# A change to a kernel

A Trainium2 kernel in raw Bass. Each change is traced through the code before it is run; then its result is given, and at the end why.

## The inputs

From the reference program:

~~~python
D_MODEL = 2048
BATCH = 1
SEQ = 256
DEPTH = 2
GRID_W = 64
N_MIXERS = 2
HEAD_DIM = 128
A_HEADS = 16
A_KV_HEADS = 4
ROPE_THETA = 10000.0
A_Q_BLOCK = 128
A_QKV_WIDTH = (A_HEADS + 2 * A_KV_HEADS) * HEAD_DIM
B_GROUPS = ((128, 1), (512, 4), (2048, 16))
B_HEADS_PER_GROUP = 8
B_Q_BLOCK = 64
B_WIDTH = len(B_GROUPS) * B_HEADS_PER_GROUP * HEAD_DIM
B_QKV_WIDTH = 3 * B_WIDTH
REL_BUCKETS = 32
REL_MAX_DISTANCE = 1024
D_FF = 5632
CONV_WIDTH = 3
EPS = 1e-6
NEG_INF = -1e30
N_A_LAYERS = (DEPTH + 1) // 2
N_B_LAYERS = DEPTH // 2
N_MIXERS_2 = 4
GROUP_WIDTH = D_MODEL // N_MIXERS_2
MIX_WIDTH = N_MIXERS_2 * GROUP_WIDTH
N_HEADS = GROUP_WIDTH // HEAD_DIM
Q_BLOCK = 128
RMS_EPS = 1e-6
NEG_INF_2 = -1e30
CMP_LEN = 32
CMP_STRIDE = 16
CMP_HIDDEN = HEAD_DIM
SEL_LEN = 64
SEL_TOPN = 16
WINDOW = 512
FORCED_BONUS = 1e6
MLA_Q_RANK = 384
MLA_KV_RANK = 128
MLA_NOPE = 128
MLA_ROPE = 64
MLA_V = 128
IN_WIDTH = sum(width for _, width in IN_SPLITS)
_drawn_inputs = setup_inputs
def setup_inputs(seed=0):
    out = dict(first_inputs(seed))
    for name, value in second_inputs(seed + 1).items():
        if name != "x":
            out[name + "_2"] = value
    return out
def setup_inputs(seed=0):
    import zlib
    import numpy as np
    out = dict(_drawn_inputs(seed))
    spreads = {}
    factors = {'a_q_gain': 8.0,
     'a_k_gain': 8.0,
     'mix_norm': 6.259,
     'conv_b': 3.063,
     'post_norm_g_2': 2.674,
     'nsa_cmp_pos_k_2': 55.004,
     'nsa_cmp_pos_v_2': 7.559,
     'mla_q_norm_g_2': 8.0,
     'mla_kv_norm_g_2': 8.0}
    for name, (base, spread) in spreads.items():
        noise = np.random.default_rng([zlib.crc32(name.encode()), seed]).standard_normal(out[name].shape)
        drawn = base * np.exp(spread * noise) if base else spread * noise
        out[name] = jnp.asarray(drawn.astype(out[name].dtype))
    for name, factor in factors.items():
        out[name] = (out[name] * factor).astype(out[name].dtype)
    return out
~~~

## The kernel

This version passes the check below. Parts that the changes do not touch are left out, as marked.

~~~python
from contextlib import ExitStack
import concourse.bass as bass
import numpy as np
from concourse import mybir
F32 = mybir.dt.float32
F32R = mybir.dt.float32r
ALU = mybir.AluOpType
ACT = mybir.ActivationFunctionType
AX_X = mybir.AxisListType.X
P = 128
TB = 2
S = TB * P
D = 2048
KT = D // P
FF = 5632
FFC = FF // P
EPS = 1e-6
NEG = -1e30
UNIT = 2048
RAW = 4
SPLIT = 2
AHEAD = 2
A_HEADS, A_KV = 16, 4
B_HEADS, B_GROUPS = 8, 3
H2 = 4
N_CMP = (S - 32) // 16 + 1
SKEW = P * (2 * S + 1)
FFN_PARTS = (16, 16, 12)
GAIN_MIX, GAIN_FFN, GAIN_PRE = 0, 2 * KT, 4 * KT
PARTS = (("sb", 2048, (512,) * 4), ("nsa", 1804, (452, 452, 450, 450)),
         ("fox", 2052, (412, 410, 410, 410, 410)), ("mla", 1088, (364, 364, 360)))
IN_WIDTH = sum(p[1] for p in PARTS)
def weight_units(w):
    units = []
    def rows(m, k0, nk, c0, nc_):
        return m[k0 * P:(k0 + nk) * P, c0:c0 + nc_].rearrange("(k p) n -> p k n", p=P)
    def by_column_group(m, k0, nk, widths):
        c0 = 0
        for wd in widths:
            for k in range(0, nk, 4):
                units.append(rows(m, k0 + k, 4, c0, wd))
            c0 += wd
    def ffn(layer):
        done = 0
        for part in FFN_PARTS:
            for j in range(part // 2):
# ... lines 47 to 53 stand in the diff
    ffn(0)
    for half in range(2):
        for pair in range(2):
            for g in range(B_GROUPS):
                for kind in range(3):
                    c0 = ((g * 3 + kind) * B_HEADS + half * 4 + pair * 2) * P
                    for k in (0, 8):
                        units.append(rows(w["b_w_qkv"][0], k, 8, c0, 256))
        for cg in range(4):
            for g in range(B_GROUPS):
                units.append(rows(w["b_w_o"][0], g * B_HEADS + half * 4, 4, cg * 512, 512))
    ffn(1)
    for layer in range(2):
        c0 = 0
        for _, width, cgs in PARTS:
            by_column_group(w["w_in_2"][layer][:, c0:c0 + width], 0, KT, cgs)
            c0 += width
        by_column_group(w["w_out_2"][layer], 0, KT, (512,) * 4)
    return units
class Core:
    pass
def make_core(nc, w, ctx):
    c = Core()
    c.nc, c.w = nc, w
    c.units = weight_units(w)
    c.u0 = 0
    c.stages = 0
    c.sems = ExitStack()
    def sb(name, shape, dt=F32):
        return ctx.enter_context(nc.sbuf_tensor(name, shape, dt))
    c.bank = [ctx.enter_context(nc.psum_tensor(f"bank{i}", [P, 512], F32)) for i in range(8)]
    c.raw = [sb(f"raw{i}", [P, UNIT]) for i in range(RAW)]
    c.high = [sb(f"high{i}", [P, UNIT], F32R) for i in range(SPLIT)]
    c.low = [sb(f"low{i}", [P, UNIT], F32R) for i in range(SPLIT)]
    c.x = sb("x", [P, TB, D])
    c.hh = sb("h_high", [P, KT, S], F32R)
    c.hl = sb("h_low", [P, KT, S], F32R)
    c.yh = sb("y_high", [P, KT, S], F32R)
    c.yl = sb("y_low", [P, KT, S], F32R)
    c.ident = sb("ident", [P, P])
    c.causal = sb("causal", [P, TB, S])
    c.gain = sb("gain", [P, 6 * KT])
    c.eps = sb("eps", [P, 1])
    c.conv_all = sb("conv", [P, 2 * 4 * 2 * FFC])
    c.conv = [c.conv_all[:, i * 8 * FFC:(i + 1) * 8 * FFC].rearrange("p (a k) -> p a k", a=4) for i in range(2)]
    c.small = [sb(f"small{i}", [P, 68]) for i in range(2)]
    c.arrived = [ctx.enter_context(nc.semaphore(f"w_arrived{i}")) for i in range(RAW)]
    c.w_high = ctx.enter_context(nc.semaphore("w_high"))
    c.w_low = ctx.enter_context(nc.semaphore("w_low"))
    c.preloaded = ctx.enter_context(nc.semaphore("preloaded"))
    c.n_preloads = 0
    c.skewed = ctx.enter_context(nc.semaphore("bias_skewed"))
    c.w_used = ctx.enter_context(nc.semaphore("w_used"))
    return c
def load_unit(c, sp, u, i=0, per=0, src=None):
    if src is None:
        if u >= len(c.units):
            return
        src = c.units[u]
    k, n = src.shape[1], src.shape[2]
    if u >= RAW:
        sp.wait_ge(c.w_low, u - RAW + 1 + i * per)
    dst = c.raw[u % RAW][:, 0:k * n].rearrange("p (k n) -> p k n", k=k)
    sp.dma_start(dst, src).then_inc(c.arrived[u % RAW], 16)
def split_high(c, act, u, i=0, per=0):
    if u >= len(c.units):
        return
    act.wait_ge(c.arrived[u % RAW], 16 * (u // RAW + 1) + i * (per // RAW * 16))
    if u >= SPLIT:
        act.wait_ge(c.w_used, u - SPLIT + 1 + i * per)
    n = c.units[u].shape[1] * c.units[u].shape[2]
    act.activation(c.high[u % SPLIT][:, 0:n], c.raw[u % RAW][:, 0:n], ACT.Copy).then_inc(c.w_high, 1)
def split_low(c, dve, u, i=0, per=0):
    if u >= len(c.units):
        return
    dve.wait_ge(c.w_high, u + 1 + i * per)
    n = c.units[u].shape[1] * c.units[u].shape[2]
    dve.tensor_tensor(c.low[u % SPLIT][:, 0:n], c.raw[u % RAW][:, 0:n],
                      c.high[u % SPLIT][:, 0:n].bitcast(F32), ALU.subtract).then_inc(c.w_low, 1)
def split_view(c, u):
    k, n = c.units[u].shape[1], c.units[u].shape[2]
    return [t[u % SPLIT][:, 0:k * n].rearrange("p (k n) -> p k n", k=k) for t in (c.high, c.low)]
# ... lines 136 to 138 left out
def three(pe, out, lh, ll, rh, rl, start, stop, skip=False):
    pe.matmul(out, lh, rh, start=start, stop=False, skip_group_check=skip)
    pe.matmul(out, lh, rl, start=False, stop=False, skip_group_check=skip)
    return pe.matmul(out, ll, rh, start=False, stop=stop, skip_group_check=skip)
# ... lines 143 to 149 left out
def stage(c):
# ... lines 151 to 153 left out
    def sb(name, shape, dt=F32):
        return st.enter_context(c.nc.sbuf_tensor(tag + name, shape, dt))
    before, c.sems = c.sems, ExitStack()
# ... lines 157 to 161 left out
    def sem(name):
        sems.append(c.sems.enter_context(c.nc.semaphore(tag + name)))
# ... lines 164 to 297 left out
        ins = pe.transpose(bank[0:wd, at:at + n], piece, c.ident[0:n, 0:n])
# ... lines 299 to 309 left out
        self.before, self.scalar, self.vector, self.jobs = None, {}, {}, {}
def token_product(c, lhs, n_groups, per_group, take, row=None, ahead=(), make_side=None):
    st, sb, sem = stage(c)
    u0 = c.u0
    n = n_groups * per_group
    with st:
        taken = sem("taken")
        row_loaded = sem("row_loaded") if row else None
        side = make_side(sb, sem, taken) if make_side else Side()
# ... lines 319 to 327 left out
        def take_group(dve, g):
            dve.wait_ge(c.w_used, u0 + (g + 1) * per_group)
            if row and g == 0:
                dve.wait_ge(row_loaded, 16)
            for t in range(TB):
                take(dve, g, c.bank[2 * (g % 2) + t], t).then_inc(taken, 1)
# ... lines 334 to 354 left out
                    split_high(c, act, u0 + j + AHEAD)
                if j % per_group == 0:
                    side_work(j // per_group - 1)
                take_jobs(group_before(j))
            side_work(n_groups - 1)
            for g in range(first_late, n_groups):
                take_jobs(g)
        @block.vector
        def _(dve):
            chain = Chain(dve, own)
            if side.before:
                side.before(chain)
            def side_work(g, i):
                if g in side.vector and 0 <= i < len(side.vector[g]):
                    if i == 0:
                        dve.wait_ge(taken, 2 * (g + 1))
                    side.vector[g][i](chain)
                left[g] = chain.n
            split_low(c, dve, u0 + 1)
            for j in range(n):
                if j < n - 1:
                    split_low(c, dve, u0 + j + AHEAD)
                side_work(j // per_group - 1, j % per_group - side.wait)
                if j % per_group == per_group - 1:
                    take_group(dve, j // per_group)
            for i in range(len(side.vector.get(n_groups - 1, ()))):
                side_work(n_groups - 1, i)
            left[n_groups - 1] = chain.n
        @block.tensor
        def _(pe):
            def transposes(group):
                for i, (g, job) in enumerate(jobs):
                    if g == group:
                        pe.wait_ge(taken, 2 * (g + 1))
                        if left[g]:
                            pe.wait_ge(own, left[g])
                        if i >= 4:
                            pe.wait_ge(cleared, i - 3)
                        transpose_job(c, pe, job, c.bank[4 + i % 4]).then_inc(turned, 1)
            for g in range(n_groups):
                if g >= 2:
                    pe.wait_ge(taken, 2 * (g - 1))
                for q in range(per_group):
                    u = u0 + g * per_group + q
                    transposes(group_before(g * per_group + q))
                    pe.wait_ge(c.w_low, u + 1)
                    wh, wl = split_view(c, u)
                    cols = wh.shape[2]
                    for t in range(TB):
                        out = c.bank[2 * (g % 2) + t][:, 0:cols]
                        for k in range(4):
                            ah, al = lhs(4 * q + k)
                            ins = three(pe, out, ah[:, t * P:(t + 1) * P], al[:, t * P:(t + 1) * P],
                                        wh[:, k, :], wl[:, k, :], q == 0 and k == 0, q == per_group - 1 and k == 3)
                    ins.then_inc(c.w_used, 1)
            for g in range(first_late, n_groups):
                transposes(g)
    c.u0 += n
def add_to_x(c):
    def take(dve, g, bank, t):
        cols = c.x[:, t, g * 512:(g + 1) * 512]
        return dve.tensor_tensor(cols, bank[:, :], cols, ALU.add)
    return take
def h_chunk(c):
    return lambda k: (c.hh[:, k, :], c.hl[:, k, :])
def y_chunk(c):
    return lambda k: (c.yh[:, k, :], c.yl[:, k, :])
def ffn(c, layer):
    norm_stage(c, GAIN_FFN + layer * KT)
    st, sb, sem = stage(c)
    with st:
        cv = sb("cv", [P, 2, 4, S])
        sg = sb("sg", [P, 2, 2, S])
        centred, conv, silu, gated, rounded, lowered, own, taken = (sem(x) for x in (
            "centred", "conv", "silu", "gated", "rounded", "lowered", "own", "taken"))
        block = st.enter_context(c.nc.Block())
        parts = []
        u = c.u0
        for part in FFN_PARTS:
            parts.append((u, (0 if not parts else parts[-1][1] + parts[-1][2]), part // 2, 4 * len(parts)))
# ... lines 435 to 440 stand in the diff
        @block.sync
        def _(sp):
            for u0, s0, slabs, _ in parts:
                for j in range(4):
                    load_unit(c, sp, u0 + j + RAW)
                with sp.Fori(0, slabs // 2 - 1) as i:
                    for j in range(4, 12):
                        load_unit(c, sp, u0 + j + RAW, i, 8, columns(i * 2 + (j // 4 + 1), (j % 4) // 2, (j % 2) * 8, s0))
                for j in range(4 * (slabs - 1), 6 * slabs):
                    load_unit(c, sp, u0 + j + RAW)
        @block.scalar
        def _(act):
            def centre(n0, s0, i=0):
                par = n0 % 2
                for q in range(4):
                    ch = (q // 2) * FFC + 2 * (s0 + n0) + q % 2
                    act.activation(cv[:, par, q, :], c.bank[2 * par + q // 2][:, (q % 2) * S:(q % 2 + 1) * S],
                                   ACT.Identity, bias=taps[:, 3, bass.ds(i * 2 + ch, 1)],
                                   scale=taps[:, 1, bass.ds(i * 2 + ch, 1)]).then_inc(centred, 1)
            def after(j, u0, s0, n0, i=0):
                if j == 1:
                    act.wait_ge(c.w_used, u0 + 4 * (n0 + 1) + i * 4)
                    centre(n0, s0, i)
                elif j == 2:
                    act.wait_ge(conv, s0 + n0 + 3 + i)
                    g = cv[:, n0 % 2, 0:2, :]
                    act.activation(g, g, ACT.Silu).then_inc(silu, 1)
                elif j == 3:
                    act.wait_ge(gated, s0 + n0 + 1 + i)
                    act.activation(c.yh[:, bass.ds(i * 2 + 2 * n0, 2), :], sg[:, n0 % 2, :, :], ACT.Copy).then_inc(rounded, 1)
            split_high(c, act, parts[0][0] + 1)
            for u0, s0, slabs, g0 in parts:
                for j in range(4):
                    split_high(c, act, u0 + j + AHEAD)
                with act.Fori(0, slabs - 2, 2) as i:
                    for s in (1, 2):
                        for j in range(4):
                            split_high(c, act, u0 + 4 * s + j + AHEAD, i, 4)
                            after(j, u0, s0, s - 1, i)
                for j in range(4):
                    split_high(c, act, u0 + 4 * (slabs - 1) + j + AHEAD)
                    after(j, u0, s0, slabs - 2)
                for j in range(2 * slabs):
                    after(j + 1, u0, s0, slabs - 1)
                    if u0 + 4 * slabs + j + AHEAD <= end:
                        split_high(c, act, u0 + 4 * slabs + j + AHEAD)
        @block.vector
        def _(dve):
            def after(j, u0, s0, n0, i=0):
                par = n0 % 2
                if j == 1:
                    dve.wait_ge(centred, 4 * (s0 + n0 + 1) + i * 4)
                    for tap, src, dst in ((0, slice(0, S - 1), slice(1, S)), (2, slice(1, S), slice(0, S - 1))):
                        for q in range(4):
                            ch = (q // 2) * FFC + 2 * (s0 + n0) + q % 2
                            v = c.bank[2 * par + q // 2][:, (q % 2) * S:(q % 2 + 1) * S]
                            out = cv[:, par, q, dst]
                            if tap:
                                dve.wait_ge(own, 4 * (s0 + n0) + q + 1 + i * 4)
                            ins = dve.scalar_tensor_tensor(out=out, in0=v[:, src], scalar=taps[:, tap, bass.ds(i * 2 + ch, 1)],
                                                           in1=out, op0=ALU.mult, op1=ALU.add)
                            if not tap:
                                ins.then_inc(own, 1)
                    ins.then_inc(conv, 1)
                elif j == 2:
                    dve.wait_ge(silu, s0 + n0 + 1 + i)
                    dve.tensor_tensor(sg[:, par, :, :], cv[:, par, 0:2, :], cv[:, par, 2:4, :], ALU.mult).then_inc(gated, 1)
                elif j == 3:
                    dve.wait_ge(rounded, s0 + n0 + 1 + i)
                    at = bass.ds(i * 2 + 2 * n0, 2)
# ... lines 511 to 518 stand in the diff
            last = None
            dve.sem_inc(conv, 2)
            split_low(c, dve, parts[0][0] + 1)
# ... lines 522 to 529 stand in the diff
                            split_low(c, dve, u0 + 4 * s + j + AHEAD, i, 4)
                            after(j, u0, s0, s - 1, i)
# ... lines 532 to 545 stand in the diff
            def slab(u0, s0, n0, i=0):
                par = n0 % 2
                pe.wait_ge(conv, s0 + n0 + 1 + i)
                for q in range(4):
                    u = u0 + 4 * n0 + q
                    pe.wait_ge(c.w_low, u + 1 + i * 4)
                    wh, wl = split_view(c, u)
                    for m in range(2):
                        out = c.bank[2 * par + q // 2][:, m * S:(m + 1) * S]
                        for k in range(8):
                            kt = (q % 2) * 8 + k
                            ins = three(pe, out, wh[:, k, m * P:(m + 1) * P], wl[:, k, m * P:(m + 1) * P],
                                        c.hh[:, kt, :], c.hl[:, kt, :],
                                        kt == 0 and m == 0, kt == 15 and m == 1, skip=True)
# ... lines 560 to 581 stand in the diff
                    for s in (1, 2):
                        slab(u0, s0, s, i)
                slab(u0, s0, slabs - 1)
                down(u0, s0, slabs, g0)
    c.u0 = u
def turn_stage(c, jobs):
    st, sb, sem = stage(c)
    with st:
        turned, taken = sem("turned"), sem("taken")
        block = st.enter_context(c.nc.Block())
        @block.tensor
        def _(pe):
            for j, job in enumerate(jobs):
                if j >= 8:
                    pe.wait_ge(taken, j - 7)
                transpose_job(c, pe, job, c.bank[j % 8]).then_inc(turned, 1)
        @block.scalar
        def _(act):
            for j, job in enumerate(jobs):
                act.wait_ge(turned, j + 1)
                take_job(act, job, c.bank[j % 8]).then_inc(taken, 1)
def head_pieces(p, t_cols, heads):
    return [p[:, t, t_cols + h * P:t_cols + (h + 1) * P] for h in heads for t in range(TB)]
def attention(c, units, joint=False):
    st, sb, sem = stage(c)
    ns = len(units[0]["segs"])
    nu = len(units)
    nout = ns if joint else 1
    ahead = 1 if ns == 1 else 0
    with st:
        prob = sb("prob", [P, 2, ns, TB, S])
        prob_t = sb("prob_t", [P, 2, ns, TB, S])
        top = sb("top", [P, 2, ns, TB])
        neg = sb("neg", [P, 2, ns, TB])
        tot = sb("tot", [P, 2, ns, TB])
        rec = sb("rec", [P, 2, ns, TB])
        out = sb("out", [P, nout, S])
        scored, masked, exped, weighted, turned, copied, valued, gated, rounded, lowered, joined, own = (sem(x) for x in (
            "scored", "masked", "exped", "weighted", "turned", "copied", "valued", "gated", "rounded", "lowered", "joined", "own"))
        block = st.enter_context(c.nc.Block())
        def s_bank(g):
            return c.bank[g % 3]
        def t_bank(g):
            return c.bank[3 + g % 2]
        def o_bank(n, s):
            return c.bank[5 + s] if joint else c.bank[5 + n % 2]
        @block.tensor
        def _(pe):
            def scores(n):
                for s, seg in enumerate(units[n]["segs"]):
                    g = n * ns + s
                    if g >= 3:
                        pe.wait_ge(masked, g - 2)
                    for qb in range(TB):
                        pairs = seg["score"](qb)
                        for i, (a, b) in enumerate(pairs):
                            ins = pe.matmul(s_bank(g)[:, qb * S:qb * S + seg["keys"]], a, b,
                                            start=i == 0, stop=i == len(pairs) - 1)
                    ins.then_inc(scored, 1)
            def turns(n):
                for s, seg in enumerate(units[n]["segs"]):
                    g = n * ns + s
                    pe.wait_ge(weighted, g + 1)
                    if g >= 2:
                        pe.wait_ge(copied, g - 1)
                    keys = seg["keys"]
                    for kb in range(max(1, keys // P)):
                        k = min(keys, P)
                        for qb in range(TB):
                            ins = pe.transpose(t_bank(g)[0:k, kb * S + qb * P:kb * S + (qb + 1) * P],
                                               prob[:, n % 2, s, qb, kb * P:kb * P + k], c.ident[:, :])
                    ins.then_inc(turned, 1)
            def values(n):
                for s, seg in enumerate(units[n]["segs"]):
                    pe.wait_ge(copied, n * ns + s + 1)
                    if s == 0 and n >= (1 if joint else 2):
                        pe.wait_ge(gated, (n if joint else n - 1) * nout)
                    k, blocks = min(seg["keys"], P), max(1, seg["keys"] // P)
                    for kb in range(blocks):
                        ins = pe.matmul(o_bank(n, s)[:, 0:S], seg["value"](kb), prob_t[0:k, n % 2, s, kb, :],
# ... lines 662 to 675 left out
        def _(dve):
            chain = Chain(dve, own)
            def maxima(n):
# ... lines 679 to 681 left out
                for s, seg in enumerate(units[n]["segs"]):
# ... lines 683 to 698 left out
            def weights(n):
# ... lines 700 to 707 left out
                for s, seg in enumerate(units[n]["segs"]):
# ... lines 709 to 719 left out
            def output(n):
                for s in range(nout):
                    m = n * nout + s
                    dve.wait_ge(valued, m + 1)
                    if m >= nout:
                        dve.wait_ge(lowered, m - nout + 1)
                    src = o_bank(n, s)[:, 0:S]
                    if units[n]["gate"] is None:
                        dve.tensor_copy(out[:, s, :], src).then_inc(gated, 1)
                    else:
                        dve.tensor_tensor(out[:, s, :], src, units[n]["gate"], ALU.mult).then_inc(gated, 1)
            def low(n):
                for s in range(nout):
                    dve.wait_ge(rounded, n * nout + s + 1)
                    kt = units[n]["out"][s]
                    dve.tensor_tensor(c.yl[:, kt, :], out[:, s, :], c.yh[:, kt, :].bitcast(F32),
                                      ALU.subtract).then_inc(lowered, 1)
# ... lines 737 to 746 left out
        def _(act):
            def exps(n):
                b = n % 2
                for s, seg in enumerate(units[n]["segs"]):
# ... lines 751 to 760 left out
            def copies(n):
                for s, seg in enumerate(units[n]["segs"]):
# ... lines 763 to 769 left out
            def high(n):
                for s in range(nout):
                    act.wait_ge(gated, n * nout + s + 1)
                    act.activation(c.yh[:, units[n]["out"][s], :], out[:, s, :], ACT.Copy).then_inc(rounded, 1)
# ... lines 774 to 780 left out
def mixer_a(c, consts):
    nh = A_HEADS + A_KV
    with ExitStack() as outer:
# ... lines 784 to 790 left out
        def take(dve, g, bank, t):
            return dve.tensor_copy(qkv[:, t, g * 512:(g + 1) * 512], bank[:, :])
        def pair(ap, i):
            return ap.rearrange("p (a b f) -> p a b f", a=2, b=2)[:, :, i, :]
        def make_side(sb, sem, taken):
            side = Side(wait=1, lag=5)
            tg = sb("tab_gain", [P, 2, 2, TB, P])
            part = sb("part", [P, 4, P])
# ... lines 799 to 801 left out
            def tables(chain):
                dve = chain.eng
                await_preloads(c, dve)
                for i in range(2):
                    for t in range(TB):
                        dve.tensor_tensor(tg[:, 0, i, t, :], tab[:, 0, t, :], gains[:, i, :], ALU.mult)
                        for b in range(2):
                            ins = dve.tensor_tensor(pair(tg[:, 1, i, t, :], b), pair(tab[:, 1, t, :], b),
                                                    pair(gains[:, i, :], 1 - b), ALU.mult)
                chain.link(ins)
            def rms(g):
                def work(act):
                    act.wait_ge(taken, 2 * (g + 1))
# ... lines 815 to 823 left out
            def rotation(g):
# ... lines 825 to 829 left out
                def partners(chain, t):
                    for b in range(2):
                        ins = chain.eng.tensor_tensor(
                            part[:, :, :].rearrange("p h (a b f) -> p h a b f", a=2, b=2)[:, :, :, b, :],
                            x3[t].rearrange("p h (a b f) -> p h a b f", a=2, b=2)[:, :, :, 1 - b, :],
                            pair(tg[:, 1, i, t, :], b).unsqueeze(1).broadcast_to([P, 4, 2, 32]), ALU.mult)
# ... lines 836 to 839 left out
                def add(chain, t):
                    chain.link(chain.eng.tensor_tensor(x3[t], x3[t], part[:, :, :], ALU.add))
# ... lines 842 to 861 left out
        token_product(c, h_chunk(c), 6, 4, take, make_side=make_side)
# ... lines 863 to 870 left out
def bias_stage(c, consts, scratch):
    st, sb, sem = stage(c)
    with st:
        table = sb("bucket_bias", [33, B_GROUPS * B_HEADS])
        hot = sb("bucket_hot", [33, B_GROUPS, 2 * S])
        rows = sb("bias_rows", [B_HEADS, B_GROUPS, 2 * S])
# ... lines 877 to 879 left out
        def _(sp):
# ... lines 881 to 883 left out
            sp.dma_start(scratch[0].rearrange("(g h) n -> h g n", g=B_GROUPS), rows[:, :, :]).then_inc(stored, 16)
# ... lines 885 to 888 left out
        def _(dve):
            dve.memset(table[32:33, :], 1.0).then_inc(filled, 1)
            for g in range(B_GROUPS):
                dve.wait_ge(product, g + 1)
                dve.tensor_copy(rows[:, g, :], c.bank[g][0:B_HEADS, :]).then_inc(copied, 1)
# ... lines 894 to 900 left out
def b_project(c, scratch, q_t, k_t, v, bias, first_head):
    st, sb, sem = stage(c)
    u0 = c.u0
    slabs = 3 * B_GROUPS
    with st:
        taken, biased = sem("taken"), sem("biased")
        block = st.enter_context(c.nc.Block())
        @block.sync
        def _(sp):
# ... lines 910 to 916 left out
            load_steps(c, sp, 2 * slabs)
            sp.wait_ge(biased, 16 * 2 * B_GROUPS * TB)
        @block.scalar
        def _(act):
            def take(m):
                act.wait_ge(c.w_used, u0 + 2 * (m + 1))
                g, kind = m // 3, m % 3
                bank = c.bank[m % 4][:, :]
                if kind < 2:
                    dst = (q_t, k_t)[kind][:, g, :, :].rearrange("p h q -> p (h q)")
                    act.activation(dst, bank, ACT.Copy, scale=P ** -0.5 if kind == 0 else 1.0).then_inc(taken, 1)
                else:
                    act.activation(v[:, :, g, :], bank.rearrange("p (t n) -> p t n", t=TB), ACT.Copy).then_inc(taken, 1)
            split_high(c, act, u0 + 1)
            for m in range(slabs):
                split_high(c, act, u0 + 2 * m + AHEAD)
                if m < slabs - 1:
                    split_high(c, act, u0 + 2 * m + 1 + AHEAD)
                take(m)
        @block.vector
        def _(dve):
            for j in range(-1, 2 * slabs - 1):
                split_low(c, dve, u0 + j + AHEAD)
        @block.tensor
        def _(pe):
            for m in range(slabs):
                if m >= 4:
                    pe.wait_ge(taken, m - 3)
                for q in range(2):
                    u = u0 + 2 * m + q
                    pe.wait_ge(c.w_low, u + 1)
                    wh, wl = split_view(c, u)
                    for i in range(2):
                        out = c.bank[m % 4][:, i * S:(i + 1) * S]
                        for k in range(8):
                            kt = 8 * q + k
                            if m % 3 < 2:
                                ops = (wh[:, k, i * P:(i + 1) * P], wl[:, k, i * P:(i + 1) * P], c.hh[:, kt, :], c.hl[:, kt, :])
                            else:
                                ops = (c.hh[:, kt, i * P:(i + 1) * P], c.hl[:, kt, i * P:(i + 1) * P], wh[:, k, :], wl[:, k, :])
                            ins = three(pe, out, *ops, kt == 0 and i == 0, kt == 15 and i == 1, skip=True)
                    ins.then_inc(c.w_used, 1)
    c.u0 += 2 * slabs
def mixer_b(c, consts, scratch):
    norm_stage(c, GAIN_MIX + KT)
    outer = ExitStack()
    with outer:
        def sb(name, shape):
            return outer.enter_context(c.nc.sbuf_tensor(name, shape, F32))
# ... lines 966 to 969 left out
        for half in range(2):
            for pair in range(2):
                b_project(c, scratch, q_t, k_t, v, bias, half * 4 + pair * 2)
# ... lines 973 to 976 left out
                attention(c, [dict(segs=[seg(i, g) for g in range(B_GROUPS)], gate=None,
                                   out=[g * 4 + pair * 2 + i for g in range(B_GROUPS)]) for i in range(2)], joint=True)
# ... lines 979 to 1009 left out
def project_part(c, layer, index, p, brow, jobs=(), ahead=(), work=None, lag=2):
# ... lines 1011 to 1013 left out
    def take(dve, g, bank, t):
        a, b = starts[g], starts[g] + groups[g]
        return dve.tensor_tensor(p[:, t, a:b], bank[:, 0:groups[g]], brow[:, a:b], ALU.add)
    def group_of(end):
        return next(g for g in range(len(groups)) if end <= starts[g] + groups[g])
    def make_side(sb, sem, taken):
        side = Side(lag=lag)
        for end, scalar, vector in (work(sb, sem, taken) if work else ()):
# ... lines 1022 to 1025 left out
        for end, job in jobs:
            side.jobs.setdefault(group_of(end), []).append(job)
        return side
    token_product(c, h_chunk(c), len(groups), 4, take, row=(brow[:, :], c.w["b_in_2"][layer, first:first + width]),
# ... lines 1030 to 1035 left out
def rotate(chain, x3, tab, t, heads, width, part):
    dve, hw = chain.eng, width // 2
    for b in range(2):
        o, q = b * hw, (1 - b) * hw
        chain.link(dve.tensor_tensor(part[:, 0:heads, o:o + hw], x3[:, :, q:q + hw],
                                     tab[:, 1, t, o:o + hw].unsqueeze(1).broadcast_to([P, heads, hw]), ALU.mult))
    chain.link(dve.tensor_tensor(x3, x3, tab[:, 0, t, 0:width].unsqueeze(1).broadcast_to([P, heads, width]), ALU.mult))
    chain.link(dve.tensor_tensor(x3, x3, part[:, 0:heads, 0:width], ALU.add))
def stick_breaking(c, q_t, k_t, value, gate_t, strict, out0):
    st, sb, sem = stage(c)
    with st:
# ... lines 1047 to 1083 left out
        def _(act):
# ... lines 1085 to 1099 left out
            def high(h):
                act.wait_ge(gated, h + 1)
                act.activation(c.yh[:, out0 + h, :], out[:, h % 2, :], ACT.Copy).then_inc(rounded, 1)
# ... lines 1103 to 1110 left out
        def _(dve):
# ... lines 1112 to 1129 left out
            def low(h):
                dve.wait_ge(rounded, h + 1)
                dve.tensor_tensor(c.yl[:, out0 + h, :], out[:, h % 2, :], c.yh[:, out0 + h, :].bitcast(F32), ALU.subtract)
# ... lines 1133 to 1141 left out
def scoped(c, outer, tag):
    def sb(name, shape, dt=F32):
        return outer.enter_context(c.nc.sbuf_tensor(f"{tag}_{name}", shape, dt))
# ... lines 1145 to 1156 left out
def compress_stage(c, tok_t, small, comp, cmp_tab, w1k, w1v, w1v_rows, w2):
    st, sb, sem = stage(c)
    with st:
# ... lines 1160 to 1162 left out
        part = c.conv_all[:, nb + 2 * N_CMP:nb + 2 * N_CMP + P].unsqueeze(1)
# ... lines 1164 to 1172 left out
        def _(dve):
# ... lines 1174 to 1183 left out
            for b in range(2):
                o, q = b * 64, (1 - b) * 64
                chain.link(dve.tensor_tensor(part[0:N_CMP, :, o:o + 64], k[:, :, q:q + 64],
                                             cmp_tab[:, 1:2, o:o + 64], ALU.mult))
            chain.link(dve.tensor_tensor(k, k, cmp_tab[:, 0:1, :], ALU.mult))
            chain.link(dve.tensor_tensor(k, k, part[0:N_CMP, :, :], ALU.add))
# ... lines 1190 to 1208 left out
def rotate_stage(c, x3, tab, heads, width):
    st, sb, sem = stage(c)
    with st:
        part = sb("rot_part", [P, heads, width])
# ... lines 1213 to 1215 left out
        def _(dve):
            chain = Chain(dve, own)
            for t in range(TB):
                rotate(chain, x3(t), tab, t, heads, width, part)
def mixer_nsa(c, layer, consts, small):
    with ExitStack() as outer:
# ... lines 1222 to 1237 left out
        def work(sb, sem, taken):
            part = sb("rot_part", [P, 4, P])
            def rotation(col, n, t):
                def vector(chain):
                    if col == 0 and t == 0:
                        await_preloads(c, chain.eng)
                    rotate(chain, heads(col, n)(t), tab, t, n, P, part)
# ... lines 1245 to 1250 left out
            def sigmoid(act):
                act.wait_ge(taken, 2 * 3)
# ... lines 1253 to 1276 left out
def forget_work(c, p, fb, forget):
    def work(sb, sem, taken):
# ... lines 1279 to 1321 left out
def latent_work(c, p, tab):
    spans = ((0, 384), (384, 512))
    def work(sb, sem, taken):
        sq = sb("lat_sq", [P, 384])
        part = sb("rot_part", [P, 1, 64])
# ... lines 1327 to 1337 left out
        def rotary(chain):
            await_preloads(c, chain.eng)
            for t in range(TB):
                rotate(chain, p[:, t, 512:576].unsqueeze(1), tab, t, 1, 64, part)
# ... lines 1342 to 1475 left out
def constants():
# ... lines 1477 to 1489 left out
    rows, cols = tables(t // 64, 32), tables(t % 64, 32)
# ... lines 1491 to 1502 left out
    return {
# ... lines 1504 to 1507 left out
        "a_rope": both_tables(np.concatenate([rows[0], cols[0]], 1), np.concatenate([rows[1], cols[1]], 1)),
# ... lines 1509 to 1531 left out
~~~

## The check

Each version is built for the chip and then run in the instruction-level simulator with its race detector on. The run must end, and the outputs must be finite and agree with the reference within bounds. A version can fail by a data race, a semaphore race, a deadlock, NaN or inf, wrong values, a read of memory that it has not written, or a refusal by the build. The simulator fills memory that was never written with NaN and refuses most reads of bytes that still belong to an earlier tile.

## Change 1, to the kernel above

~~~diff
--- before.py
+++ after.py
@@ -47,7 +47,10 @@
                 for half in range(2):
                     for k in (0, 8):
                         units.append(rows(w["w_up"][layer], k, 8, half * FF + (done + 2 * j) * P, 256))
-            by_column_group(w["w_down"][layer], done, part, (512,) * 4)
+            for pair in range(2):
+                for k in range(0, part, 4):
+                    for cg in range(2):
+                        units.append(rows(w["w_down"][layer], done + k, 4, (2 * pair + cg) * 512, 512))
             done += part
     by_column_group(w["a_w_qkv"][0], 0, KT, (512,) * 6)
     by_column_group(w["a_w_o"][0], 0, KT, (512,) * 4)
@@ -435,6 +438,8 @@
             u += 2 * part + part
         end = u
         taps = c.conv[layer]
+        def final_unit(slabs, g):
+            return (g // 2) * slabs + slabs - 2 + g % 2
         def columns(n, half, k, s0):
             return c.w["w_up"][layer][k * P:(k + 8) * P, bass.ds((n + s0) * 256 + half * FF, 256)]\
                 .rearrange("(k p) n -> p k n", p=P)
@@ -511,8 +516,7 @@
                     dve.tensor_tensor(c.yl[:, at, :], sg[:, par, :, :], c.yh[:, at, :].bitcast(F32),
                                       ALU.subtract).then_inc(lowered, 1)
             def take(u0, slabs, g):
-                per = slabs // 2
-                dve.wait_ge(c.w_used, u0 + 4 * slabs + (g + 1) * per)
+                dve.wait_ge(c.w_used, u0 + 4 * slabs + final_unit(slabs, g) + 1)
                 for t in range(TB):
                     cols = c.x[:, t, g * 512:(g + 1) * 512]
                     dve.tensor_tensor(cols, c.bank[4 + 2 * (g % 2) + t][:, :], cols, ALU.add).then_inc(taken, 1)
@@ -522,8 +526,8 @@
             for u0, s0, slabs, g0 in parts:
                 for j in range(4):
                     split_low(c, dve, u0 + j + AHEAD)
-                    if j == 1 and last:
-                        take(*last, 3)
+                    if j < 2 and last:
+                        take(*last, 2 + j)
                 with dve.Fori(0, slabs - 2, 2) as i:
                     for s in (1, 2):
                         for j in range(4):
@@ -532,14 +536,15 @@
                 for j in range(4):
                     split_low(c, dve, u0 + 4 * (slabs - 1) + j + AHEAD)
                     after(j, u0, s0, slabs - 2)
-                per = slabs // 2
                 for j in range(2 * slabs):
                     after(j + 1, u0, s0, slabs - 1)
                     if u0 + 4 * slabs + j + AHEAD <= end:
                         split_low(c, dve, u0 + 4 * slabs + j + AHEAD)
-                    if j >= per and j % per == 1:
-                        take(u0, slabs, j // per - 1)
+                    for g in range(2):
+                        if j == final_unit(slabs, g):
+                            take(u0, slabs, g)
                 last = (u0, slabs)
+            take(*last, 2)
             take(*last, 3)
         @block.tensor
         def _(pe):
@@ -560,22 +565,23 @@
                     ins.then_inc(c.w_used, 1)
             def down(u0, s0, slabs, g0):
                 per = slabs // 2
-                for g in range(4):
-                    if g0 + g >= 2:
-                        pe.wait_ge(taken, 2 * (g0 + g - 1))
+                for pair in range(2):
                     for q in range(per):
-                        u = u0 + 4 * slabs + g * per + q
-                        pe.wait_ge(c.w_low, u + 1)
-                        if g == 0:
-                            pe.wait_ge(lowered, s0 + 2 * (q + 1))
-                        wh, wl = split_view(c, u)
-                        for t in range(TB):
-                            out = c.bank[4 + 2 * (g % 2) + t][:, :]
-                            for k in range(4):
-                                ins = three(pe, out, c.yh[:, 4 * q + k, t * P:(t + 1) * P],
-                                            c.yl[:, 4 * q + k, t * P:(t + 1) * P], wh[:, k, :], wl[:, k, :],
-                                            q == 0 and k == 0, q == per - 1 and k == 3)
-                        ins.then_inc(c.w_used, 1)
+                        for g in (2 * pair, 2 * pair + 1):
+                            if q == 0 and g0 + g >= 2:
+                                pe.wait_ge(taken, 2 * (g0 + g - 1))
+                            u = u0 + 4 * slabs + pair * 2 * per + 2 * q + g % 2
+                            pe.wait_ge(c.w_low, u + 1)
+                            if g == 0:
+                                pe.wait_ge(lowered, s0 + 2 * (q + 1))
+                            wh, wl = split_view(c, u)
+                            for t in range(TB):
+                                out = c.bank[4 + 2 * (g % 2) + t][:, :]
+                                for k in range(4):
+                                    ins = three(pe, out, c.yh[:, 4 * q + k, t * P:(t + 1) * P],
+                                                c.yl[:, 4 * q + k, t * P:(t + 1) * P], wh[:, k, :], wl[:, k, :],
+                                                q == 0 and k == 0, q == per - 1 and k == 3)
+                            ins.then_inc(c.w_used, 1)
             for u0, s0, slabs, g0 in parts:
                 slab(u0, s0, 0)
                 with pe.Fori(0, slabs - 2, 2) as i:
~~~

### Trace

1. Hunks in order.
 - `weight_units`: the `w_down` units are listed by column pair, then by k, then by `cg`. Touches `c.units` order only.
 - `ffn`: a new helper `final_unit(slabs, g)`.
 - `take`: its `c.w_used` threshold uses `final_unit`.
 - Vector, first loop of each part: takes 2 and 3 of the previous part at j = 0 and 1 (before, only take 3 at j = 1). Touches `c.x`, banks 4 to 7, `taken`.
 - Vector, down loop: takes 0 and 1 at `j == final_unit`; after all parts, takes 2 and 3.
 - Tensor `down`: loops become pair, q, g; unit index `pair * 2 * per + 2 * q + g % 2`; the `taken` wait applies only at q == 0.

2. Unit count and order. `FFN_PARTS` gives slabs 8, 8, 6 and per 4, 4, 3. For part 16 the new list has 2 pairs x 4 k x 2 cg = 16 units, equal to 2*slabs; for part 12 it is 2 x 3 x 2 = 12. So `u += 2 * part + part` still holds. Each unit is `rows(..., done + k, 4, (2 * pair + cg) * 512, 512)`, 4 x 512 = 2048 elements, exactly `UNIT`. The position of (pair, k=4q, cg) is pair*slabs + 2q + cg, and the tensor side computes `pair * 2 * per + 2 * q + g % 2` with 2*per = slabs. For slabs 8, pair 1, q 3, g 3: 8 + 6 + 1 = 15, the last unit, covering columns 1536 to 2047. The order of consumption is also the list order 0, 1, 2, ..., so `w_used` still counts units in sequence. This closes the pairing of weights and products.

3. Does `final_unit` name the last unit of each group? For g = 0, 1, 2, 3 with slabs 8 it gives 6, 7, 14, 15; with slabs 6 it gives 4, 5, 10, 11. The last q is per-1, at 2(per-1) + g%2 = slabs-2 + g%2. They agree. `take` waits for `c.w_used` at that index + 1, and the increment is on the unit's last matmul, so the groups of both `t` are complete. The Trainium skill states that matmuls complete in program order.

4. Two accumulation groups are now open together. Does one's start clear the other's bits? Group g writes `c.bank[4 + 2 * (g % 2) + t]`: g = 0 uses banks 4 and 5, g = 1 uses 6 and 7. The Trainium skill's PSUM page limits the clear to the one 2 KiB bank holding the output. Each output fills its own bank (512 fp32), with start at q == 0, k == 0 and stop at the last q, k == 3. All k sums land in the same order as before, so values are unchanged.

5. Bank reuse inside a part. Pair 1, g = 2, q = 0 waits `taken >= 2 * (g0 + 1)`. In part 0 that is 2: take 0, two increments, has read banks 4 and 5. For g = 3 the wait is 4: take 1 has read banks 6 and 7. Take 0 may run while unit slabs-1 is written, but that unit is in banks 6 and 7 and take 0 reads 4 and 5. For q > 0 no wait is needed because the same group remains open and its take waits for its final unit.

6. Bank reuse across parts. Part 1 has g0 = 4. g = 0 waits `taken >= 6`, which includes take 2 of part 0 (banks 4, 5); g = 1 waits 8, which includes take 3 (banks 6, 7). All takes are issued on the vector engine in order 0, 1, 2, 3, so the counter has a single incrementer and an unambiguous meaning. The slabs of part 1 use banks 0 to 3 and do not meet the late takes.

7. Can vector and tensor block each other in the down loop? Slabs 8: at j = 6 vector issues the split of unit 8, which needs `w_high` for 8; scalar's split of 8 needs unit 6 used. Unit 6 needs `w_low` of unit 6, issued at j = 4, so it proceeds. Take 0 then waits for unit 6 used: already required. At j = 7, split of 9 needs unit 7 used, whose low half was issued at j = 5; take 1 follows. Tensor unit 8 needs `w_low` 8 (j = 6) and take 0 (j = 6), both met; unit 9 needs take 1 (j = 7). No cycle. With slabs 6 the takes fall at j = 4 and 5 with the same distances.

8. The `lowered` wait. It is still under `g == 0`, and for each q the g = 0 unit comes immediately before g = 1, with pair 1 later on the same queue. For q the threshold is s0 + 2(q+1), slabs 2q and 2q+1, matching yh chunks 4q to 4q+3. The tightest case is slabs 6, q = 2, unit 4: it needs s0 + 6, the last slab. Its `lowered` is issued by vector at j = 2 via `after(3)`. Up to there vector needs splits as far as unit 3, which needs unit 1 used; units 0 and 1 need only s0 + 2. Scalar at j = 2 likewise follows split 3. So unit 4 is not awaited before its own input exists. At j = 4, take 0 comes after that.

9. Late takes and the next part. Part 1, j = 0: the split of new unit u0+2 needs unit u0 used, a slab product. That slab waits `conv >= s0 + 1`; `conv` starts at 2 and all s0 = 8 previous slabs have incremented, giving 10. So it runs without the take. Take 2 then waits `w_used >= u0 - 1`, already met. At j = 1, the split of u0+3 needs unit u0+1, also free of `taken`; take 3 follows. No tensor wait on `taken` precedes part 1's `down`. After part 2, vector issues takes 2 and 3, whose thresholds end-1 and end are reached by the tensor queue with no further `taken` wait.

10. Read-modify-write of `c.x` on the vector engine without a direct wait. The Trainium skill warns that a same-engine read after write is not safe by itself. Take 2 of part 0 writes columns 1024 to 1535; take 2 of part 1 reads them. Between stands a chain: `.then_inc(taken, 1)`, the tensor wait `taken >= 6` at g = 0, then `w_used`, then the wait in the later `take`. For take 3 the link is the wait for 8 at g = 1. Takes 0 and 1 link through g = 2 and 3 of their own part. The adjacent final takes 2 and 3 touch disjoint columns and banks.

11. yh and yl reuse. Slots repeat per part. Part 1's first writes to yh follow `act.wait_ge(c.w_used, u0 + 4 * (n0 + 1) + i * 4)` in `after(1)`, which exceeds every down unit of part 0. Pair 1 rereads all chunks before that count. This also closes the yl write, which follows `rounded`.

12. Names and remaining users. `per` is no longer used on the vector side: the removed `per = slabs // 2` served only the removed condition and the old `take`. `last` is a local of the same function, and `j < 2 and last` skips part 0. Sync's `range(4 * (slabs - 1), 6 * slabs)` and both splits take units by index with unchanged shapes. Operands keep their memories and engines, and no space is added.

13. Every new order agrees on both sides. The riskiest access is part p+1's start matmul on banks 4 and 5 while take 2 of part p is deferred; `pe.wait_ge(taken, 2 * (g0 + g - 1))` at q == 0 closes it. The splitting pipeline shows no cycle, and the sums keep their order. The forecast is that the version passes.

Verdict before the run: it passes the check (chance of passing: 95 in 100).

### Result

The version passed the check. It also gave the right result on a Trainium2 chip.

## Why change 1 passed

A near version deadlocked:

~~~text
DeadlockException: Deadlock detected!
simulate(): machine quiescent with 18 timeline(s) still parked — deadlock:
  core 0 I-2845: parked on SemWait { wait: SyncWait { sync_type: semaphore, id: 105, ant_name: Some("w_low"), wait_mode: sem_ge_imm, wait_value: Some(83), wait_reg: None }, receive_overhead_ns: 0 }
  core 0 I-3372: parked on SemWait { wait: SyncWait { sync_type: semaphore, id: 108, ant_name: Some("w_used"), wait_mode: sem_ge_imm, wait_value: Some(81), wait_reg: None }, receive_overhead_ns: 8 }
[cut]
~~~

From that version to this one:

~~~diff
--- before.py
+++ after.py
@@ -542,5 +542,5 @@
                         split_low(c, dve, u0 + 4 * slabs + j + AHEAD)
                     for g in range(2):
-                        if j == final_unit(slabs, g) + 2:
+                        if j == final_unit(slabs, g):
                             take(u0, slabs, g)
                 last = (u0, slabs)
~~~

The tight place is the down loop's vector order. The order is pair, q, g, so both accumulation groups of a pair stay open and pair 1 begins at down unit `slabs`. Its first unit (g = 2, q = 0) waits for take 0 through `pe.wait_ge(taken, 2 * (g0 + g - 1))`. `if j == final_unit(slabs, g):` puts takes 0 and 1 at j = 6 and 7 for 8 slabs, before any split that needs pair 1.

The near version had `final_unit(slabs, g) + 2`, so take 0 stood at j = 8, after the split of down unit 10. In the first part the qkv and output units (24 + 16) and 32 slab units come first, so down unit 10 is unit 82. `split_high` of 82 waits for `w_used` 81, the use of unit 80; the message shows that wait. Unit 80 is g = 2, q = 0, which waits for `taken` 2, hence for take 0, which is queued behind `split_low` of 82. That closes a cycle. The parked `w_low` 83 is likely the sync load of unit 86 (RAW = 4), a bystander. The vector and tensor waits are not in the printed part of the message.

The rule is the code's own: with SPLIT = 2, a take must precede the split two units past the unit it releases.

The trace in hindsight. The forecast was right. Step 7 decided it: it placed take 0 at j = 6 and take 1 at j = 7, ahead of what units 8 and 9 need, which is exactly the distance that the near version lost. Steps 5 and 6 supplied the `taken` thresholds 2, 4, 6 and 8, and step 9 closed the deferred takes 2 and 3. The pass settles the doubts about a cycle and the weight pairing for these inputs, and the chip run also gave the right result. No deciding step rested on left-out lines.

To carry over. When accumulation groups are interleaved, recheck where each bank's evacuation sits in its engine's queue. It must come before any operand split that needs, through the split ring's depth, the unit which waits for that evacuation.
